# A change to a kernel

A Trainium2 kernel in Tile for eight cores. Each change is traced through the code before it is run; then its result is given, and at the end why.

## The inputs

From the reference program:

~~~python
D_MODEL = 1024
BATCH = 1
SEQ = 512
DEPTH = 2
POOL_WINDOWS = (2, 4, 8, 16)
POOL_GROUP = 128
POOL_WIDTH = POOL_GROUP * len(POOL_WINDOWS)
ATTN_HEADS = 8
HEAD_DIM = 64
ATTN_WIDTH = ATTN_HEADS * HEAD_DIM
MOBA_BLOCK = 256
MOBA_TOPK = 3
Q_CHUNK = 64
RNN_BLOCKS = 10
RNN_BLOCK = 128
RNN_WIDTH = RNN_BLOCKS * RNN_BLOCK
RNN_CONV = 4
RG_C = 8.0
D_FF = 2816
FFN_CONV = 3
EPS = 1e-6
NEG_INF = -1e30
N_EVEN = (DEPTH + 1) // 2
N_ODD = DEPTH // 2
kernel_name = "hybrid_pool_moba_rglru_convffn"
_drawn_inputs = setup_float32
def setup_float32(seed: int = 0) -> dict:
    key = jax.random.key(0)
    ks = jax.random.split(key, 24)
    f32 = jnp.float32
    nrm = lambda k, shape, s: jax.random.normal(k, shape, f32) * s
    u = jax.random.uniform(ks[16], (N_ODD, RNN_WIDTH), f32, minval=0.9, maxval=0.999)
    a0 = u ** (1.0 / RG_C)
    return {
        "x": nrm(ks[0], (BATCH, SEQ, D_MODEL), 1.0),
        "norm_mix": 1.0 + nrm(ks[1], (DEPTH, D_MODEL), 0.05),
        "norm_ffn": 1.0 + nrm(ks[2], (DEPTH, D_MODEL), 0.05),
        "pa_w_in": nrm(ks[3], (N_EVEN, D_MODEL, POOL_WIDTH + 3 * ATTN_WIDTH), D_MODEL ** -0.5),
        "pa_pool_w": nrm(ks[4], (N_EVEN, len(POOL_WINDOWS), POOL_GROUP, POOL_GROUP), POOL_GROUP ** -0.5),
        "pa_pool_scale": 1.0 + nrm(ks[5], (N_EVEN, POOL_WIDTH), 0.1),
        "pa_q_gain": 1.0 + nrm(ks[6], (N_EVEN, HEAD_DIM), 0.05),
        "pa_k_gain": 1.0 + nrm(ks[7], (N_EVEN, HEAD_DIM), 0.05),
        "pa_w_out": nrm(ks[8], (N_EVEN, POOL_WIDTH + ATTN_WIDTH, D_MODEL), (POOL_WIDTH + ATTN_WIDTH) ** -0.5),
        "rg_w_in": nrm(ks[9], (N_ODD, D_MODEL, 2 * RNN_WIDTH), D_MODEL ** -0.5),
        "rg_conv_w": nrm(ks[10], (N_ODD, RNN_CONV, RNN_WIDTH), RNN_CONV ** -0.5),
        "rg_conv_b": nrm(ks[11], (N_ODD, RNN_WIDTH), 0.01),
        "rg_w_a": nrm(ks[12], (N_ODD, RNN_BLOCKS, RNN_BLOCK, RNN_BLOCK), RNN_BLOCK ** -0.5),
        "rg_b_a": nrm(ks[13], (N_ODD, RNN_WIDTH), 0.01),
        "rg_w_x": nrm(ks[14], (N_ODD, RNN_BLOCKS, RNN_BLOCK, RNN_BLOCK), RNN_BLOCK ** -0.5),
        "rg_b_x": nrm(ks[15], (N_ODD, RNN_WIDTH), 0.01),
        "rg_lambda": jnp.log(a0) - jnp.log1p(-a0),
        "rg_w_out": nrm(ks[17], (N_ODD, RNN_WIDTH, D_MODEL), RNN_WIDTH ** -0.5),
        "ffn_w_in": nrm(ks[18], (DEPTH, D_MODEL, 2 * D_FF), D_MODEL ** -0.5),
        "ffn_conv_w": nrm(ks[19], (DEPTH, FFN_CONV, 2 * D_FF), FFN_CONV ** -0.5),
        "ffn_conv_b": nrm(ks[20], (DEPTH, 2 * D_FF), 0.01),
        "ffn_w_out": nrm(ks[21], (DEPTH, D_FF, D_MODEL), D_FF ** -0.5),
    }
def setup_float32(seed=0):
    import zlib
    import numpy as np
    out = dict(_drawn_inputs(seed))
    spreads = {}
    factors = {'pa_q_gain': 5.427,
     'pa_k_gain': 5.878,
     'rg_b_a': 64.0,
     'rg_b_x': 57.636,
     'ffn_conv_b': 5.215,
     'rg_conv_b': 2.929}
    for name, (base, spread) in spreads.items():
        noise = np.random.default_rng([zlib.crc32(name.encode()), seed]).standard_normal(out[name].shape)
        drawn = base * np.exp(spread * noise) if base else spread * noise
        out[name] = __import__('jax').numpy.asarray(drawn.astype(out[name].dtype))
    for name, factor in factors.items():
        out[name] = (out[name] * factor).astype(out[name].dtype)
    return out
def setup_inputs():
    return {k: jnp.asarray(v).astype(jnp.bfloat16) for k, v in setup_float32(0).items()}
~~~

## The kernel

This version passes the check below. Lines that stand in the diff are not repeated here, as marked.

~~~python
# ... lines 1 to 3 stand in the diff
BF = mybir.dt.bfloat16
F32 = mybir.dt.float32
I32 = mybir.dt.int32
A = mybir.AluOpType
F = mybir.ActivationFunctionType
AX = mybir.AxisListType
D = 1024
S = 512
KT = 8
FH = 352
# ... lines 14 to 38 stand in the diff
        _build(tc, ins, outs, es)
def _build(tc, ins, outs, es):
    nc = tc.nc
    V, ACT, PE, PL, SP = nc.vector, nc.scalar, nc.tensor, nc.gpsimd, nc.sync
    out = outs[0]
    C = es.enter_context(tc.sbuf_pool(name="const", bufs=1))
# ... lines 45 to 57 stand in the diff
    pidg = PL.partition_id()
    def dsl(p, mult, n, base=0):
# ... lines 60 to 80 stand in the diff
        SP.dma_start(
            out=win[:, :, dst:dst + 64],
            in_=wi[0, :, dsl(pid, 64, 64, src)].rearrange("(k p) c -> p k c", p=128),
# ... lines 84 to 112 stand in the diff
    wo = ins["pa_w_out"]
    SP.dma_start(out=wog[:], in_=wo[0, bass.ds(g0 * 128, 128), :])
    wcat = C.tile([128, D], BF, name="wcat")
    SP.dma_start(out=wcat[64:128, :], in_=wo[0, dsl(pid, 64, 64, 512), :])
    SP.dma_start(
        out=xresb[:],
        in_=ins["x"][0].rearrange("(j r t) (q c) -> r (t q) j c", j=4, r=8, q=8)[dsl(pid, 1, 1)].rearrange("o p j c -> (o p) j c"),
    )
    w1, w2 = [], []
    def load_ffn(l):
        a = C.tile([128, KT, 2 * FH], BF, name=f"w1_{l}")
        for h in range(2):
            SP.dma_start(
                out=a[:, :, h * FH:(h + 1) * FH],
                in_=ins["ffn_w_in"][l, :, dsl(pid, FH, FH, 2816 * h)].rearrange("(k p) c -> p k c", p=128),
            )
        b = C.tile([128, 3, D], BF, name=f"w2_{l}")
        SP.dma_start(out=b[:, 0:2, :], in_=ins["ffn_w_out"][l, 0:256, :].rearrange("(k p) c -> p k c", p=128))
        SP.dma_start(out=b[0:96, 2, :], in_=ins["ffn_w_out"][l, 256:352, :])
# ... lines 132 to 137 stand in the diff
            out=rwin[:, :, 256 * h:256 * h + 256],
            in_=ins["rg_w_in"][0, :, bass.ds(b0 * 128 + 1280 * (1 - h), 256)].rearrange("(k p) c -> p k c", p=128),
        )
    rwa = C.tile([128, 2, 2, 128], BF, name="rwa")
    for i, nm in enumerate(("rg_w_a", "rg_w_x")):
        SP.dma_start(
            out=rwa[:, i],
            in_=ins[nm].rearrange("o b c d -> (o b c) d")[rgc, :].rearrange("(b c) d -> c b d", b=2),
        )
    rwo = C.tile([128, 2, D], BF, name="rwo")
    SP.dma_start(out=rwo[:], in_=ins["rg_w_out"][0, rgc, :].rearrange("(b c) d -> c b d", b=2))
    load_ffn(1)
    NLE, GELU = "natural_log_exp_and_others", "gelu_apprx_tanh_and_others"
    ACT.preload_act_table_set(NLE)
    from concourse.masks import make_identity
    idf = C.tile([128, 128], F32, name="idf")
    make_identity(nc, idf[:])
    idb = C.tile([128, 128], BF, name="idb")
    V.tensor_copy(out=idb[:], in_=idf[:])
    mneg = C.tile([128, 128], BF, name="mneg")
    bd64 = C.tile([128, 128], BF, name="bd64")
# ... lines 159 to 168 stand in the diff
    V.memset(tiny[:], 1e-18)
    lnh = C.tile([128, 1], F32, name="lnh")
    V.memset(lnh[:], float(np.log(0.5)))
    onec = C.tile([128, 1], F32, name="onec")
# ... lines 173 to 180 stand in the diff
    for l in range(4):
        for c, (t0, n) in enumerate(CHUNKS):
            for j in range(n):
                RS[l, t0 + j] = RS[l - 2, t0 + j] if l > 1 else C.tile([128, 8, 128], BF, name=f"rs{l}_{t0 + j}")
            if l < 3:
                AG[l, c] = C.tile([128, 8, KT, n, 16], BF, name=f"ag{l}_{c}")
    FIN = {t: C.tile([128, D], BF, name=f"fin{t}") for t in range(4)}
    shared = [b[:] for b in [v for k, v in RS.items() if k[0] < 2] + list(AG.values()) + list(FIN.values())]
    nsem = 16 + 3 * NCH + 4
    cc = es.enter_context(tc.collective(replica_groups=[list(range(8))], shared_outs=shared, sems=nsem))
# ... lines 191 to 209 stand in the diff
        return t[:].bitcast(BF)
    def x_transpose(j):
        tp = ps("z", "tp0")
        tb = bfv(tp)
        for k in range(KT):
            PE.transpose(tb[:, 128 * k:128 * k + 128], x0[:, j, 128 * k:128 * k + 128], idb[:])
        tpv = tb.rearrange("p (k t) -> p k t", k=KT)
        V.tensor_copy(out=hT0[:, 0:4, 128 * j:128 * j + 128], in_=tpv[:, 0:4, :])
        ACT.activation(out=hT0[:, 4:8, 128 * j:128 * j + 128], in_=tpv[:, 4:8, :], func=F.Copy)
    def x_stat(j):
        junk = W.tile([128, D], BF, name="junk0")
        if j % 2 == 0:
            ACT.activation(out=junk[:], in_=x0[:, j, :], func=F.Square, accum_out=ss0[:, j, 0:1])
        else:
            V.scalar_tensor_tensor(out=junk[:], in0=x0[:, j, :], scalar=1.0, in1=x0[:, j, :], op0=A.mult, op1=A.mult, accum_out=ss0[:, j, 0:1])
    def x_rstd(c):
        t0, n = CHUNKS[c]
        t1 = t0 + n
# ... lines 228 to 293 stand in the diff
        PE.matmul(sc[:, q], idb[:], mneg[:], start=False, stop=True)
        st = W.tile([128, 4], F32, name="st", bufs=4)
        V.tensor_reduce(out=st[:, 0:1], in_=sc[:, 0:128 * nk], axis=AX.X, op=A.max, negate=True)
        pr = W.tile([128, S], BF, name="pr")
        ACT.activation(out=pr[:, 0:128 * nk], in_=sc[:, 0:128 * nk], func=F.Exp, bias=st[:, 0:1], accum_out=st[:, 1:2])
        V.reciprocal(out=st[:, 2:3], in_=st[:, 1:2])
        dg = W.tile([128, 128], BF, name="dg")
        V.tensor_scalar(out=dg[:], in0=idb[:], scalar1=st[:, 2:3], scalar2=None, op0=A.mult)
        at[j] = (pr, dg)
    def att_b(j):
        pr, dg = at[j]
        nk = j + 1
        pp = ps("z", "pp")
        for kb in range(nk):
            PE.matmul(pp[:, 128 * kb:128 * kb + 128], pr[:, 128 * kb:128 * kb + 128], dg[:], start=True, stop=True)
        prT = W.tile([128, S], BF, name="prT")
        V.tensor_copy(out=prT[:, 0:128 * nk], in_=pp[:, 0:128 * nk])
        at[j] = prT
    def att_c(j):
# ... lines 313 to 321 stand in the diff
        sem = next(sems)
        dst = RS[l, t]
        inc = cc.remote_dma_broadcast_einops(
            dst[:], pob[:], remote_sem=sem, rearrange="R (S t) (q c) -> S (t q) R c", sizes=dict(t=16, q=8, c=128)
        )
        cc.wait_inc(sem, inc, acquire=[dst[:]])
    def out_proj(l, c, lhs, wts):
        t0, n = CHUNKS[c]
        K = len(lhs)
# ... lines 331 to 337 stand in the diff
                yield 0.43 * (K - 1)
        for j in range(n):
            pob = W.tile([128, D], BF, name="pob", bufs=3)
            for h in range(2):
                po = pos[j, h]
                PE.matmul(po[:], lhs[K - 1][:, 128 * j:128 * j + 128], wts[K - 1][:, 512 * h:512 * h + 512], start=(K == 1), stop=True)
                if h == 0:
                    V.tensor_copy(out=pob[:, 0:512], in_=po[:])
                else:
                    ACT.activation(out=pob[:, 512:1024], in_=po[:], func=F.Copy)
            send_rs(l, t0 + j, pob)
            yield 0.43
# ... lines 350 to 356 stand in the diff
            t = t0 + j
            rp = nb[:, 128 * j:128 * j + 128]
            for r in range(8):
                PE.matmul(rp, idb[:], RS[l, t][:, r, :], start=(r == 0), stop=(r == 7))
            if last:
                xo = W.tile([128, 128], BF, name="xo")
                V.tensor_tensor(out=xo[:], in0=rp, in1=xres[:, t, :], op=A.add)
                sem = next(sems)
                inc = cc.remote_dma_broadcast_einops(
                    FIN[t][:], xo[:], remote_sem=sem, repeat="R (t q) c -> S (R t) (q c)", sizes=dict(t=16, q=8, c=128)
                )
                cc.wait_inc(sem, inc, acquire=[FIN[t][:]])
                SP.dma_start(out=out[0, 128 * t:128 * t + 128, :], in_=FIN[t][:])
            else:
# ... lines 371 to 399 stand in the diff
            in1=gv.unsqueeze(3).broadcast_to([128, KT, n, 16]),
            op=A.mult,
        )
# ... lines 403 to 451 stand in the diff
    def rg_in(l, c):
# ... lines 453 to 462 stand in the diff
                PE.matmul(zg[:, T * b:T * b + T], rwin[:, k, 256 + 128 * b:384 + 128 * b], h_rhs(l, c, k), start=(k == 0), stop=(k == KT - 1))
# ... lines 464 to 470 stand in the diff
        yield 0.43
        e = W.tile([128, 2, T], F32, name="e", bufs=1)
        V.scalar_tensor_tensor(out=e[:], in0=tri[:, 1], scalar=1.0, in1=xc[:], op0=A.add, op1=A.mult)
        th = W.tile([128, 2, T], F32, name="th", bufs=1)
        for b in range(2):
            ACT.activation(out=th[:, b, :], in_=tri[:, 0, b, :], func=F.Tanh, scale=sp4[:, b:b + 1], bias=sp4[:, b:b + 1])
        ge = W.tile([128, 2, T], BF, name="rge")
        ACT.activation(out=ge[:].rearrange("p b t -> p (b t)"), in_=zg[:, 0:2 * T], func=F.Gelu_apprx_tanh)
        ACT.preload_act_table_set(NLE)
        a_ = W.tile([128, 2, T], F32, name="a", bufs=1)
        for b in range(2):
            ACT.activation(out=a_[:, b, :], in_=tri[:, 0, b, :], func=F.Exp, scale=nsp4[:, b:b + 1], bias=nsp4[:, b:b + 1])
        m_ = W.tile([128, 2, T], F32, name="m", bufs=1)
        V.tensor_tensor(out=m_[:], in0=a_[:], in1=a_[:], op=A.mult)
        V.scalar_tensor_tensor(out=m_[:], in0=m_[:], scalar=1.0, in1=th[:], op0=A.add, op1=A.mult)
        ACT.activation(out=m_[:], in_=m_[:], func=F.Ln, bias=tiny[:])
        ACT.activation(out=m_[:], in_=m_[:], func=F.Exp, scale=0.5, bias=lnh[:])
        ACT.preload_act_table_set(GELU)
        V.tensor_tensor(out=e[:], in0=e[:], in1=m_[:], op=A.mult)
        ys = []
        for b in range(2):
            hsb = W.tile([128, T], F32, name=f"hsc{b}", bufs=2)
            init = 0.0 if c == 0 else hstate[b]
            V.tensor_tensor_scan(out=hsb[:], data0=a_[:, b, :], data1=e[:, b, :], initial=init, op0=A.mult, op1=A.add)
            hstate[b] = hsb[:, T - 1:T]
            y = W.tile([128, T], BF, name=f"yr{b}")
            V.tensor_tensor(out=y[:], in0=hsb[:], in1=ge[:, b, :], op=A.mult)
            ys.append(y[:])
        rg[c] = ys
    def rg_out(l, c):
        yield from out_proj(l, c, rg[c], [rwo[:, 0, :], rwo[:, 1, :]])
    def run(g):
        for _ in g:
            pass
    def merge(ag, ng, t=0.0):
        want = next(ng, None) if ng is not None else None
        for cost in ag:
            t += cost
            while want is not None and want <= t:
                want = next(ng, None)
        while want is not None:
            want = next(ng, None)
    x_transpose(0)
# ... lines 514 to 549 stand in the diff
        ACT.activation(out=wcat[0:64, 512 * h:512 * h + 512], in_=fp[0:64, :], func=F.Copy)
    run(out_proj(0, 0, [ycat[:, 0:256]], [wcat[:]]))
    att_a(2)
    att_a(3)
    vbp = ps("nb", "vbp")
    vbb = bfv(vbp)
    for k in range(KT):
        PE.transpose(vbb[:, 32 * k:32 * k + 32], vecB[:, 128 * k:128 * k + 128], idb[0:32, 0:32])
    V.tensor_copy(out=vtB[:], in_=vbb[:, 0:256].rearrange("p (k r) -> p k r", k=KT))
    V.tensor_copy(out=xres[:], in_=xresb[:])
    att_b(2)
    att_c(2)
    att_b(3)
    att_c(3)
    sp4 = C.tile([128, 2], F32, name="sp4")
    spt = C.tile([128, 4], F32, name="spt")
    lam = vtB[:, 0:2, 17]
    V.tensor_scalar(out=spt[:, 2:4], in0=lam, scalar1=-1.0, scalar2=None, op0=A.mult)
    V.tensor_tensor(out=spt[:, 0:2], in0=spt[:, 2:4], in1=lam, op=A.min)
    V.tensor_scalar(out=spt[:, 2:4], in0=spt[:, 2:4], scalar1=0.0, scalar2=None, op0=A.max)
    ACT.activation(out=spt[:, 0:2], in_=spt[:, 0:2], func=F.Exp)
    ACT.activation(out=spt[:, 0:2], in_=spt[:, 0:2], func=F.Ln, bias=onec[:])
    V.tensor_tensor(out=sp4[:], in0=spt[:, 0:2], in1=spt[:, 2:4], op=A.add)
    nsp4 = C.tile([128, 2], F32, name="nsp4")
    V.tensor_scalar(out=nsp4[:], in0=sp4[:], scalar1=-4.0, scalar2=None, op0=A.mult)
    V.tensor_scalar(out=sp4[:], in0=sp4[:], scalar1=4.0, scalar2=None, op0=A.mult)
    hb = C.tile([128, 2, 2], F32, name="hb")
    V.tensor_scalar(out=hb[:], in0=vtB[:, 0:2, 15:17], scalar1=0.5, scalar2=None, op0=A.mult)
    ACT.preload_act_table_set(GELU)
    merge(out_proj(0, 1, [ycat[:, 256:512]], [wcat[:]]), reduce_norm(0, 0), 0.0)
    merge(layer_ffn(1, 0, 0), reduce_norm(0, 1))
    merge(layer_ffn(1, 0, 1), reduce_norm(1, 0))
    for b in range(2):
        V.tensor_scalar(out=rwo[:, b, :], in0=rwo[:, b, :], scalar1=vtB[:, b, 18:19], scalar2=None, op0=A.mult)
    merge(rg_in(2, 0), reduce_norm(1, 1))
    run(rg_in(2, 1))
    run(rg_out(2, 0))
    merge(rg_out(2, 1), reduce_norm(2, 0))
    merge(layer_ffn(3, 1, 0), reduce_norm(2, 1))
    merge(layer_ffn(3, 1, 1), reduce_norm(3, 0))
    run(reduce_norm(3, 1))
~~~

## The check

Each version is built for the chip and then run in the instruction-level simulator with its race detector on. The run must end, and the outputs must be finite and agree with the reference within bounds. A version can fail by a data race, a semaphore race, a deadlock, NaN or inf, wrong values, a read of memory that it has not written, or a refusal by the build. The simulator fills memory that was never written with NaN and refuses most reads of bytes that still belong to an earlier tile. Tile gives a tile its slot at its first write; tiles of one tag take their slots in the order in which the code first writes them, while other ready work may be reordered; a deadlock over slots is found when the kernel is built.

## Change 1, to the kernel above

~~~diff
--- before.py
+++ after.py
@@ -1,3 +1,4 @@
+import ml_dtypes
 import numpy as np
 from concourse import mybir
 import concourse.bass as bass
@@ -14,25 +15,30 @@
 CHUNKS = [(0, 2), (2, 2)]
 EPS = 1e-6
 NEG = -1.0e30
+NOFF = (2.6, (3.4, 4.3), 7.4)
 def input_shard_spec():
     return {"ffn_w_out": (None, ("core_a", "core_b", "hbm"), None)}
 def _tables():
-    tab = np.zeros((8, 8, 512), np.float32)
-    inv = np.zeros((8, 512), np.float32)
+    tab = np.zeros((8, 5, 512), np.float32)
+    pm = np.zeros((8, 128, 4, 128), np.float32)
+    pos = np.arange(512)
+    s, t = np.arange(128)[:, None], np.arange(128)[None, :]
     for r in range(8):
         b0 = (5 * r) // 4
         n = 128 * b0 + np.arange(256)
         tab[r, 0, :256] = (n >= 160 * r) & (n < 160 * (r + 1))
+        tab[r, 1:3, :] = 2.0 ** (-(r + 1))
+        tab[r, 3, :] = (pos // 256) * 256
+        tab[r, 4, :] = pos % 256
         w = (2, 4, 8, 16)[r // 2]
-        tab[r, 1, :128] = float(w >= 4)
-        tab[r, 2, :128] = float(w >= 8)
-        tab[r, 3, :128] = float(w >= 16)
-        tab[r, 4:6, :] = 2.0 ** (-(r + 1))
-        pos = np.arange(512)
-        tab[r, 6, :] = (pos // 256) * 256
-        tab[r, 7, :] = pos % 256
-        inv[r] = 1.0 / np.minimum(pos + 1, w)
-    return tab, inv
+        inw = (s <= t) & (s > t - w)
+        pm[r, :, 0] = inw / w - (s == t)
+        pm[r, :, 1] = (s - 128 > t - w) / w
+        first = inw / np.minimum(t + 1.0, w) - (s == t)
+        hi = first.astype(ml_dtypes.bfloat16).astype(np.float32)
+        pm[r, :, 2] = hi
+        pm[r, :, 3] = first - hi
+    return tab, pm
 def kernel(tc, ins, outs):
     from contextlib import ExitStack
     with ExitStack() as es:
@@ -45,13 +51,12 @@
     W = es.enter_context(tc.sbuf_pool(name="work", bufs=2))
     P = es.enter_context(tc.psum_pool(name="ps", bufs=1))
     NCH = len(CHUNKS)
-    BUFS = {"z": 3, "po": 4, "nb": 1}
+    BUFS = {"z": 7, "nb": 1}
     def ps(tag, name):
         return P.tile([128, 512], F32, tag=tag, bufs=BUFS[tag], name=name)
-    tab_np, inv_np = _tables()
-    import ml_dtypes
+    tab_np, pm_np = _tables()
     tab = nc.inline_tensor(tab_np.astype(ml_dtypes.bfloat16), name="core_tab")
-    invt = nc.inline_tensor(inv_np, name="core_inv")
+    pmt = nc.inline_tensor(pm_np.astype(ml_dtypes.bfloat16), name="core_pool")
     ET = mybir.EngineType
     es.enter_context(tc.manual_schedule(engines={ET.PE, ET.Activation, ET.DVE}))
     pid = SP.partition_id()
@@ -60,21 +65,21 @@
         return bass.ds(p * mult + base, n)
     b0 = pid * 5 // 4
     g0 = pid // 2
-    b0g = pidg * 5 // 4
     g0g = pidg // 2
-    vecA = C.tile([32, 1024], BF, name="vecA")
+    vec0 = C.tile([2, 1024], BF, name="vec0")
+    vecG = C.tile([2, 128], BF, name="vecG")
     vecB = C.tile([32, 1024], BF, name="vecB")
-    V.memset(vecA[:], 0.0)
-    V.memset(vecB[:], 0.0)
+    PL.memset(vecB[:], 0.0)
     x0 = C.tile([128, 4, D], BF, name="x0")
     xv = ins["x"][0].rearrange("(j p) d -> p j d", p=128)
     xres = C.tile([128, 4, 128], F32, name="xres")
     xresb = C.tile([128, 4, 128], BF, name="xresb")
     SP.dma_start(out=x0[:, 0:1, :], in_=xv[:, 0:1, :])
     SP.dma_start(out=x0[:, 1:2, :], in_=xv[:, 1:2, :])
-    ACT.dma_start(out=vecA[0:2, :], in_=ins["norm_mix"][:, :])
-    ACT.dma_start(out=vecA[2:3, 0:64], in_=ins["pa_q_gain"][:, :])
-    ACT.dma_start(out=vecA[2:3, 64:128], in_=ins["pa_k_gain"][:, :])
+    ACT.dma_start(out=vec0[:], in_=ins["norm_mix"][:, :])
+    ACT.dma_start(out=vecG[0:1, 0:64], in_=ins["pa_q_gain"][:, :])
+    ACT.dma_start(out=vecG[0:1, 64:128], in_=ins["pa_k_gain"][:, :])
+    ACT.dma_start(out=vecB[0:2, :], in_=ins["norm_ffn"][:, :])
     win = C.tile([128, KT, 256], BF, name="win")
     wi = ins["pa_w_in"]
     for dst, src in ((0, 512), (64, 1024), (128, 0), (192, 1536)):
@@ -84,29 +89,26 @@
         )
     SP.dma_start(out=x0[:, 2:3, :], in_=xv[:, 2:3, :])
     SP.dma_start(out=x0[:, 3:4, :], in_=xv[:, 3:4, :])
-    PL.dma_start(out=vecA[3:6, 0:128], in_=tab[dsl(pidg, 1, 1), 1:4, 0:128].rearrange("o a b -> (o a) b"))
-    PL.dma_start(out=vecA[6:7, 0:128], in_=ins["pa_pool_scale"][:, bass.ds(g0g * 128, 128)])
     qT = C.tile([128, S], BF, name="qT")
     kT = C.tile([128, S], BF, name="kT")
-    PL.dma_start(out=qT[64:66, :], in_=tab[dsl(pidg, 1, 1), 4:6, :].rearrange("o a b -> (o a) b"))
-    PL.dma_start(out=kT[64:66, :], in_=tab[dsl(pidg, 1, 1), 6:8, :].rearrange("o a b -> (o a) b"))
-    invc = C.tile([64, S], F32, name="invc")
-    PL.dma_start(out=invc[:], in_=invt[dsl(pidg, 1, 1), :].broadcast_to([64, S]))
-    PL.dma_start(out=vecB[0:2, :], in_=ins["norm_ffn"][:, :])
-    PL.dma_start(
-        out=vecB[2:8, 0:768].rearrange("r (h c) -> r h c", h=2)[:, :, 0:FH],
-        in_=ins["ffn_conv_w"].rearrange("l k (h c) -> (l k) h c", h=2)[:, :, dsl(pidg, FH, FH)],
-    )
-    PL.dma_start(
-        out=vecB[8:10, 0:768].rearrange("r (h c) -> r h c", h=2)[:, :, 0:FH],
-        in_=ins["ffn_conv_b"].rearrange("l (h c) -> l h c", h=2)[:, :, dsl(pidg, FH, FH)],
-    )
+    PL.dma_start(out=qT[64:66, :], in_=tab[dsl(pidg, 1, 1), 1:3, :].rearrange("o a b -> (o a) b"))
+    PL.dma_start(out=kT[64:66, :], in_=tab[dsl(pidg, 1, 1), 3:5, :].rearrange("o a b -> (o a) b"))
+    PL.dma_start(out=vecG[1:2, :], in_=ins["pa_pool_scale"][:, bass.ds(g0g * 128, 128)])
+    pmat = C.tile([128, 4, 128], BF, name="pmat")
+    PL.dma_start(out=pmat[:], in_=pmt[dsl(pidg, 1, 1)].rearrange("o p a t -> (o p) a t"))
     rgc = bass.ds(b0 * 128, 256)
-    rgcg = bass.ds(b0g * 128, 256)
-    PL.dma_start(out=vecB[10:14, 0:256], in_=ins["rg_conv_w"][0, :, rgcg])
-    for i, nm in enumerate(("rg_conv_b", "rg_b_a", "rg_b_x", "rg_lambda")):
-        PL.dma_start(out=vecB[14 + i:15 + i, 0:256], in_=ins[nm][:, rgcg])
-    PL.dma_start(out=vecB[18:19, 0:256], in_=tab[dsl(pidg, 1, 1), 0, 0:256])
+    def load_vectors():
+        for c0, nm in ((2, "ffn_conv_w"), (8, "ffn_conv_b")):
+            src = ins[nm].rearrange("l k (h c) -> (l k) h c", h=2) if c0 == 2 else ins[nm].rearrange("l (h c) -> l h c", h=2)
+            n = 6 if c0 == 2 else 2
+            SP.dma_start(
+                out=vecB[c0:c0 + n, 0:768].rearrange("r (h c) -> r h c", h=2)[:, :, 0:FH],
+                in_=src[:, :, dsl(pid, FH, FH)],
+            )
+        SP.dma_start(out=vecB[10:14, 0:256], in_=ins["rg_conv_w"][0, :, rgc])
+        for i, nm in enumerate(("rg_conv_b", "rg_b_a", "rg_b_x", "rg_lambda")):
+            SP.dma_start(out=vecB[14 + i:15 + i, 0:256], in_=ins[nm][:, rgc])
+        SP.dma_start(out=vecB[18:19, 0:256], in_=tab[dsl(pid, 1, 1), 0, 0:256])
     pw = C.tile([64, 128], BF, name="pw")
     SP.dma_start(out=pw[:], in_=ins["pa_pool_w"].rearrange("o g c d -> (o g c) d")[dsl(pid, 64, 64), :])
     wog = C.tile([128, D], BF, name="wog")
@@ -132,6 +134,7 @@
         w1.append(a)
         w2.append(b)
     load_ffn(0)
+    load_vectors()
     rwin = C.tile([128, KT, 512], BF, name="rwin")
     for h in range(2):
         SP.dma_start(
@@ -159,10 +162,8 @@
     V.memset(bd64[:], 0.0)
     V.memset(bd64[0:64, 0:64], 1.0 / 64)
     V.memset(bd64[64:128, 64:128], 1.0 / 64)
-    epsm = C.tile([128, 128], F32, name="epsm")
-    V.memset(epsm[:], EPS)
-    onem = C.tile([128, 64], F32, name="onem")
-    V.memset(onem[:], 1.0)
+    epsI = C.tile([128, 128], F32, name="epsI")
+    V.tensor_scalar(out=epsI[:], in0=idf[:], scalar1=EPS, scalar2=None, op0=A.mult)
     epsc = C.tile([128, 1], F32, name="epsc")
     V.memset(epsc[:], EPS)
     tiny = C.tile([128, 1], F32, name="tiny")
@@ -173,8 +174,6 @@
     V.memset(onec[:], 1.0)
     magic = C.tile([128, 4], I32, name="magic")
     V.memset(magic[:], 0x5F3759DF)
-    PADU = 16
-    us = [C.tile([64, PADU + S], F32, name=f"us{i}") for i in range(5)]
     bd8 = C.tile([128, 16, 8], F32, name="bd8")
     RS = {}
     AG = {}
@@ -191,19 +190,15 @@
     sems = iter(cc.sems)
     PL.memset(mneg[:], 0.0)
     PL.affine_select(out=mneg[:], in_=mneg[:], compare_op=A.is_ge, fill=NEG, base=0, pattern=[[-1, 128]], channel_multiplier=1)
-    for u in us:
-        PL.memset(u[:, 0:PADU], 0.0)
     PL.memset(bd8[:], 1.0 / D)
     PL.affine_select(out=bd8[:], in_=bd8[:], compare_op=A.is_ge, fill=0.0, base=0, pattern=[[-8, 16], [0, 8]], channel_multiplier=1)
     PL.affine_select(out=bd8[:], in_=bd8[:], compare_op=A.is_ge, fill=0.0, base=7, pattern=[[8, 16], [0, 8]], channel_multiplier=-1)
     hT0 = C.tile([128, KT, S], BF, name="hT0")
-    vb = C.tile([128, S], BF, name="vb")
-    vn = C.tile([128, 4, 64], BF, name="vn")
+    uvn = C.tile([128, 4, 128], BF, name="uvn")
     ycat = C.tile([128, S], BF, name="ycat")
     ss0 = C.tile([128, 4, 4], F32, name="ss0")
-    dgv = C.tile([128, 4, 128], F32, name="dgv")
-    dgr = C.tile([128, 4, 128], F32, name="dgr")
-    vtA = C.tile([128, KT, 8], F32, name="vtA")
+    vt0 = C.tile([128, KT, 2], F32, name="vt0")
+    vtG = C.tile([128, 2], F32, name="vtG")
     vtB = C.tile([128, KT, 32], F32, name="vtB")
     halo = {}
     def bfv(t):
@@ -228,66 +223,45 @@
         V.tensor_scalar(out=ss0[:, t0:t1, 1], in0=ss0[:, t0:t1, 0], scalar1=1.0 / D, scalar2=EPS, op0=A.mult, op1=A.add)
         ACT.activation(out=ss0[:, t0:t1, 2], in_=ss0[:, t0:t1, 1], func=F.Ln)
         ACT.activation(out=ss0[:, t0:t1, 3], in_=ss0[:, t0:t1, 2], func=F.Exp, scale=-0.5)
-        for j in range(t0, t1):
-            V.tensor_scalar(out=dgv[:, j, :], in0=idf[:], scalar1=ss0[:, j, 1:2], scalar2=None, op0=A.mult)
-            V.tensor_scalar(out=dgr[:, j, :], in0=idf[:], scalar1=ss0[:, j, 3:4], scalar2=None, op0=A.mult)
-    def pa_in(c):
+    def pa_qk(c):
+        t0, n = CHUNKS[c]
+        a, b = 128 * t0, 128 * (t0 + n)
+        z = ps("z", "zqk")
+        for k in range(KT):
+            PE.matmul(z[:, 0:b - a], win[:, k, 0:128], hT0[:, k, a:b], start=(k == 0), stop=(k == KT - 1))
+        sq = W.tile([128, b - a], BF, name="sq")
+        ACT.activation(out=sq[:], in_=z[:, 0:b - a], func=F.Square)
+        return z, sq
+    def pa_uv(c):
+        t0, n = CHUNKS[c]
+        zuv = ps("z", "zuv")
+        for j in range(n):
+            t = t0 + j
+            for k in range(KT):
+                PE.matmul(zuv[:, 128 * j:128 * j + 128], hT0[:, k, 128 * t:128 * t + 128], win[:, k, 128:256], start=(k == 0), stop=(k == KT - 1))
+        return zuv
+    def pa_uv_out(c, zuv):
+        t0, n = CHUNKS[c]
+        for j in range(n):
+            V.tensor_scalar(out=uvn[:, t0 + j, :], in0=zuv[:, 128 * j:128 * j + 128], scalar1=ss0[:, t0 + j, 3:4], scalar2=None, op0=A.mult)
+    def pa_ms(c, z, sq):
         t0, n = CHUNKS[c]
         T = 128 * n
         a, b = 128 * t0, 128 * (t0 + n)
-        zs = []
-        for m in range(2):
-            z = ps("z", f"zin{m}")
-            for k in range(KT):
-                PE.matmul(z[:, 0:T], win[:, k, 128 * m:128 * m + 128], hT0[:, k, a:b], start=(k == 0), stop=(k == KT - 1))
-            zs.append(z)
-        return zs
-    def pa_mid(c, zs):
-        t0, n = CHUNKS[c]
-        T = 128 * n
-        a, b = 128 * t0, 128 * (t0 + n)
-        zqk, zuv = zs
-        sq = W.tile([128, T], BF, name="sq")
-        ACT.activation(out=sq[:], in_=zqk[:, 0:T], func=F.Square)
-        ACT.activation(out=vb[64:128, a:b], in_=zuv[64:128, 0:T], func=F.Copy)
-        rb = ps("po", "rb")
-        for j in range(n):
-            PE.matmul(rb[0:64, 128 * j:128 * j + 128], onem[:], dgr[:, t0 + j, :], start=True, stop=True)
-        vp = ps("po", "vp")
-        vpb = bfv(vp)
-        for j in range(n):
-            PE.transpose(vpb[:, 64 * j:64 * j + 64], vb[64:128, a + 128 * j:a + 128 * j + 128], idb[64:128, 64:128])
-        ms = ps("po", "ms")
+        ms = ps("z", "ms")
         PE.matmul(ms[:, 0:T], bd64[:], sq[:], start=True, stop=False)
         for j in range(n):
-            PE.matmul(ms[:, 128 * j:128 * j + 128], epsm[:], dgv[:, t0 + j, :], start=False, stop=(j == n - 1))
+            PE.matmul(ms[:, 128 * j:128 * j + 128], ss0[:, t0 + j, 1:2].broadcast_to([128, 128]), epsI[:], start=False, stop=(j == n - 1))
         rr = W.tile([128, T], F32, name="rr")
         ACT.activation(out=rr[:], in_=ms[:, 0:T], func=F.Ln)
         ACT.activation(out=rr[:], in_=rr[:], func=F.Exp, scale=-0.5)
-        rbs = W.tile([64, T], F32, name="rbs")
-        V.tensor_copy(out=rbs[:], in_=rb[0:64, 0:T])
-        V.tensor_tensor(out=us[0][:, PADU + a:PADU + b], in0=zuv[0:64, 0:T], in1=rbs[:], op=A.mult)
-        for j in range(n):
-            V.tensor_scalar(out=vn[:, t0 + j, :], in0=vpb[:, 64 * j:64 * j + 64], scalar1=ss0[:, t0 + j, 3:4], scalar2=None, op0=A.mult)
-        V.scalar_tensor_tensor(out=qT[0:64, a:b], in0=zqk[0:64, 0:T], scalar=vtA[0:64, 0, 2:3], in1=rr[0:64, :], op0=A.mult, op1=A.mult)
-        V.scalar_tensor_tensor(out=kT[0:64, a:b], in0=zqk[64:128, 0:T], scalar=vtA[64:128, 0, 2:3], in1=rr[64:128, :], op0=A.mult, op1=A.mult)
-    def pa_pool(c):
-        t0, n = CHUNKS[c]
-        T = 128 * n
-        a, b = 128 * t0, 128 * (t0 + n)
-        o = PADU
-        pt = W.tile([64, T], F32, name="pt")
-        PL.tensor_tensor(out=us[1][:, o + a:o + b], in0=us[0][:, o + a:o + b], in1=us[0][:, o + a - 1:o + b - 1], op=A.add)
-        for i, sh in ((1, 2), (2, 4), (3, 8)):
-            PL.tensor_scalar(out=pt[:], in0=us[i][:, o + a - sh:o + b - sh], scalar1=vtA[0:64, 0, 2 + i:3 + i], scalar2=0.0, op0=A.mult, op1=A.add)
-            PL.tensor_tensor(out=us[i + 1][:, o + a:o + b], in0=us[i][:, o + a:o + b], in1=pt[:], op=A.add)
-        PL.tensor_tensor(out=pt[:], in0=us[4][:, o + a:o + b], in1=invc[:, a:b], op=A.mult)
-        PL.tensor_tensor(out=ycat[0:64, a:b], in0=pt[:], in1=us[0][:, o + a:o + b], op=A.subtract)
+        V.scalar_tensor_tensor(out=qT[0:64, a:b], in0=z[0:64, 0:T], scalar=vtG[0:64, 0:1], in1=rr[0:64, :], op0=A.mult, op1=A.mult)
+        V.scalar_tensor_tensor(out=kT[0:64, a:b], in0=z[64:128, 0:T], scalar=vtG[64:128, 0:1], in1=rr[64:128, :], op0=A.mult, op1=A.mult)
     at = {}
     def att_a(j):
         nk = j + 1
         q = slice(128 * j, 128 * j + 128)
-        sc = ps("po", "sc")
+        sc = ps("z", "sc")
         if j:
             PE.matmul(sc[:, 0:128 * j], qT[0:66, q], kT[0:66, 0:128 * j], start=True, stop=True)
         PE.matmul(sc[:, q], qT[0:66, q], kT[0:66, q], start=True, stop=False)
@@ -313,9 +287,15 @@
         prT = at[j]
         nk = j + 1
         av = ps("z", "av")
+        if j == 0:
+            PE.matmul(av[0:64, 0:128], uvn[:, 0, 0:64], pmat[:, 2, :], start=True, stop=False)
+            PE.matmul(av[0:64, 0:128], uvn[:, 0, 0:64], pmat[:, 3, :], start=False, stop=True)
+        else:
+            PE.matmul(av[0:64, 0:128], uvn[:, j, 0:64], pmat[:, 0, :], start=True, stop=False)
+            PE.matmul(av[0:64, 0:128], uvn[:, j - 1, 0:64], pmat[:, 1, :], start=False, stop=True)
         for kb in range(nk):
-            PE.matmul(av[64:128, 0:128], vn[:, kb, :], prT[:, 128 * kb:128 * kb + 128], start=(kb == 0), stop=(kb == nk - 1))
-        ACT.activation(out=ycat[64:128, 128 * j:128 * j + 128], in_=av[64:128, 0:128], func=F.Copy)
+            PE.matmul(av[64:128, 0:128], uvn[:, kb, 64:128], prT[:, 128 * kb:128 * kb + 128], start=(kb == 0), stop=(kb == nk - 1))
+        ACT.activation(out=ycat[:, 128 * j:128 * j + 128], in_=av[:, 0:128], func=F.Copy)
     def h_rhs(l, c, k):
         return AG[l - 1, c][:, :, k, :, :].rearrange("p r j t -> p j r t")
     def send_rs(l, t, pob):
@@ -331,7 +311,7 @@
         pos = {}
         for j in range(n):
             for h in range(2):
-                po = pos[j, h] = ps("po", "po")
+                po = pos[j, h] = ps("z", "po")
                 for i in range(K - 1):
                     PE.matmul(po[:], lhs[i][:, 128 * j:128 * j + 128], wts[i][:, 512 * h:512 * h + 512], start=(i == 0), stop=False)
             if K > 1:
@@ -350,7 +330,7 @@
     def reduce_norm(l, c):
         t0, n = CHUNKS[c]
         last = l == 3
-        yield 1.6
+        yield NOFF[0]
         nb = ps("nb", "nb")
         ss = W.tile([128, n], F32, name="ss")
         for j in range(n):
@@ -371,29 +351,30 @@
                 V.tensor_tensor(out=xres[:, t, :], in0=rp, in1=xres[:, t, :], op=A.add)
                 junk = W.tile([128, 128], BF, name="junk")
                 ACT.activation(out=junk[:], in_=xres[:, t, :], func=F.Square, accum_out=ss[:, j:j + 1])
-            yield (2.4, 3.6)[j]
+            yield NOFF[1][j]
         if last:
             return
         sp = nb[:, 256:256 + n]
         PE.matmul(sp, bd8[:].rearrange("p a b -> p (a b)"), ss[:], start=True, stop=True)
         nt = W.tile([128, 4, n], F32, name="nt")
         v, y, t = nt[:, 0, :], nt[:, 1, :], nt[:, 2, :]
-        V.tensor_scalar(out=v, in0=sp, scalar1=EPS, scalar2=None, op0=A.add)
-        V.tensor_single_scalar(out=nt[:, 3, :].bitcast(I32), in_=v.bitcast(I32), scalar=1, op=A.logical_shift_right)
-        V.tensor_tensor(out=y.bitcast(I32), in0=magic[:, 0:n], in1=nt[:, 3, :].bitcast(I32), op=A.subtract)
+        ACT.activation(out=v, in_=sp, func=F.Identity, bias=epsc[:])
+        PL.tensor_single_scalar(out=nt[:, 3, :].bitcast(I32), in_=v.bitcast(I32), scalar=1, op=A.logical_shift_right)
+        PL.tensor_tensor(out=y.bitcast(I32), in0=magic[:, 0:n], in1=nt[:, 3, :].bitcast(I32), op=A.subtract)
         for it in range(2):
-            V.tensor_tensor(out=t, in0=y, in1=y, op=A.mult)
-            V.scalar_tensor_tensor(out=t, in0=t, scalar=-0.5, in1=v, op0=A.mult, op1=A.mult)
-            V.scalar_tensor_tensor(out=y, in0=t, scalar=1.5, in1=y, op0=A.add, op1=A.mult)
+            PL.tensor_tensor(out=t, in0=y, in1=y, op=A.mult)
+            PL.tensor_tensor(out=t, in0=t, in1=v, op=A.mult)
+            PL.tensor_scalar(out=t, in0=t, scalar1=-0.5, scalar2=1.5, op0=A.mult, op1=A.add)
+            PL.tensor_tensor(out=y, in0=t, in1=y, op=A.mult)
         hn = W.tile([128, n, 128], BF, name="hn")
         for j in range(n):
-            V.tensor_scalar(out=hn[:, j, :], in0=xres[:, t0 + j, :], scalar1=nt[:, 1, j:j + 1], scalar2=None, op0=A.mult)
-        yield 5.6
+            ACT.activation(out=hn[:, j, :], in_=xres[:, t0 + j, :], func=F.Copy, scale=nt[:, 1, j:j + 1])
+        yield NOFF[2]
         tb = nb[:, 384:512].bitcast(BF)
         for j in range(n):
             PE.transpose(tb[:, 128 * j:128 * j + 128], hn[:, j, :], idb[:])
         hs = W.tile([128, KT, n, 16], BF, name="hs")
-        gv = (vtB[:, :, 0:1], vtA[:, :, 1:2], vtB[:, :, 1:2])[l]
+        gv = (vtB[:, :, 0:1], vt0[:, :, 1:2], vtB[:, :, 1:2])[l]
         V.tensor_tensor(
             out=hs[:],
             in0=tb.rearrange("p (j t q) -> p q j t", j=n, q=8),
@@ -403,49 +384,66 @@
         sem = next(sems)
         inc = cc.remote_dma_broadcast_einops(AG[l, c][:], hs[:], remote_sem=sem, repeat="R p k j t -> S p R k j t")
         cc.wait_inc(sem, inc, acquire=[AG[l, c][:]])
-    def in_tile(l, c, wsb, c0, m, H, key, tag="z"):
+    def in_tile(l, c, wsb, c0, m, H, key):
         t0, n = CHUNKS[c]
         T = 128 * n
-        z = ps(tag, "z")
+        z = ps("z", "z")
         for k in range(KT):
             PE.matmul(z[0:m, H:H + T], wsb[:, k, c0:c0 + m], h_rhs(l, c, k), start=(k == 0), stop=(k == KT - 1))
-        if H:
-            if c == 0:
-                V.memset(z[0:m, 0:H], 0.0)
-            else:
-                V.tensor_copy(out=z[0:m, 0:H], in_=halo[key][0:m, 0:H])
-            if c + 1 < NCH:
-                if key not in halo:
-                    halo[key] = C.tile([128, 4], F32, name="halo_" + key)
-                V.tensor_copy(out=halo[key][0:m, 0:H], in_=z[0:m, T:T + H])
+        if c == 0:
+            V.memset(z[0:m, 0:H], 0.0)
+        else:
+            V.tensor_copy(out=z[0:m, 0:H], in_=halo[key][0:m, 0:H])
         return z
-    def conv(z, m, T, taps, wcol, bcol, dst):
-        tm = W.tile([128, T], F32, name="tm", bufs=3)
-        ACT.activation(out=tm[0:m, :], in_=z[0:m, taps - 1:taps - 1 + T], func=F.Identity, scale=wcol(taps - 1), bias=bcol)
+    def save_halo(c, z, m, H, key):
+        t0, n = CHUNKS[c]
+        T = 128 * n
+        if c + 1 < NCH:
+            halo[key] = C.tile([128, 4], F32, name="halo_" + key)
+            V.tensor_copy(out=halo[key][0:m, 0:H], in_=z[0:m, T:T + H])
+    def conv_head(z, m, T, taps, w, b):
+        tm = W.tile([128, T], F32, name="tm", bufs=4)
+        ACT.activation(out=tm[0:m, :], in_=z[0:m, taps - 1:taps - 1 + T], func=F.Identity, scale=w(taps - 1), bias=b)
+        return tm
+    def conv_pair(zs, tms, dsts, m, T, taps, ws):
         for i in range(taps - 2, -1, -1):
-            o = dst if i == 0 else tm[0:m, :]
-            V.scalar_tensor_tensor(out=o, in0=z[0:m, i:i + T], scalar=wcol(i), in1=tm[0:m, :], op0=A.mult, op1=A.add)
+            for z, tm, d, w in zip(zs, tms, dsts, ws):
+                o = d if i == 0 else tm[0:m, :]
+                V.scalar_tensor_tensor(out=o, in0=z[0:m, i:i + T], scalar=w(i), in1=tm[0:m, :], op0=A.mult, op1=A.add)
     def layer_ffn(l, f, c):
         t0, n = CHUNKS[c]
         T = 128 * n
         r = 2 + 3 * f
         ys = []
+        def gate(mi, m, d, eng):
+            ge = W.tile([128, T], BF, name="ge")
+            ACT.activation(out=ge[0:m, :], in_=d[1][0:m, :], func=F.Gelu_apprx_tanh)
+            y = W.tile([128, T], BF, name=f"y{mi}")
+            eng.tensor_tensor(out=y[0:m, :], in0=ge[0:m, :], in1=d[0][0:m, :], op=A.mult)
+            ys.append(y[0:m, :])
+        prev = None
         for mi in range(3):
             m = 128 if mi < 2 else 96
-            res = []
+            zs, tms, ws = [], [], []
             for h in range(2):
+                kk = mi + 3 * h
+                ws.append(lambda i, kk=kk: vtB[0:m, kk, r + i:r + i + 1])
                 z = in_tile(l, c, w1[f], h * FH + 128 * mi, m, 2, f"f{f}_{mi}_{h}")
-                d = W.tile([128, T], BF, name=f"cv{h}", bufs=2)
-                kk = mi + 3 * h
-                conv(z, m, T, 3, lambda i: vtB[0:m, kk, r + i:r + i + 1], vtB[0:m, kk, 8 + f:9 + f], d[0:m, :])
-                res.append(d)
-                if h == 1:
-                    ge = W.tile([128, T], BF, name="ge")
-                    ACT.activation(out=ge[0:m, :], in_=res[1][0:m, :], func=F.Gelu_apprx_tanh)
-                    y = W.tile([128, T], BF, name=f"y{mi}")
-                    V.tensor_tensor(out=y[0:m, :], in0=ge[0:m, :], in1=res[0][0:m, :], op=A.mult)
-                    ys.append(y[0:m, :])
-                yield 0.86
+                zs.append(z)
+                tms.append(conv_head(z, m, T, 3, ws[h], vtB[0:m, kk, 8 + f:9 + f]))
+                if h == 0:
+                    yield 0.95
+            ds = [W.tile([128, T], BF, name=f"cv{h}", bufs=3) for h in range(2)]
+            conv_pair(zs, tms, [d[0:m, :] for d in ds], m, T, 3, ws)
+            for h in range(2):
+                save_halo(c, zs[h], m, 2, f"f{f}_{mi}_{h}")
+            if prev:
+                gate(*prev, PL)
+            prev = (mi, m, ds)
+            if mi < 2:
+                yield 0.95
+        gate(*prev, V)
+        yield 0.95
         yield from out_proj(l, c, ys, [w2[f][:, 0, :], w2[f][:, 1, :], w2[f][0:96, 2, :]])
     hstate = {}
     rg = {}
@@ -453,10 +451,18 @@
         t0, n = CHUNKS[c]
         T = 128 * n
         xc = W.tile([128, 2, T], BF, name="xc")
+        zs, tms, ws = [], [], []
         for b in range(2):
+            ws.append(lambda i, b=b: vtB[:, b, 10 + i:11 + i])
             z = in_tile(l, c, rwin, 128 * b, 128, 3, f"r{b}")
-            conv(z, 128, T, 4, lambda i: vtB[:, b, 10 + i:11 + i], vtB[:, b, 14:15], xc[:, b, :])
-            yield 0.86
+            zs.append(z)
+            tms.append(conv_head(z, 128, T, 4, ws[b], vtB[:, b, 14:15]))
+            if b == 0:
+                yield 0.95
+        conv_pair(zs, tms, [xc[:, b, :] for b in range(2)], 128, T, 4, ws)
+        for b in range(2):
+            save_halo(c, zs[b], 128, 3, f"r{b}")
+        yield 0.95
         zg = ps("z", "zgate")
         for b in range(2):
             for k in range(KT):
@@ -464,7 +470,7 @@
             yield 0.86
         tri = W.tile([128, 2, 2, T], F32, name="tri", bufs=1)
         for b in range(2):
-            z = ps("po", "zri")
+            z = ps("z", "zri")
             for i in range(2):
                 PE.matmul(z[:, T * i:T * i + T], rwa[:, i, b, :], xc[:, b, :], start=True, stop=True)
                 ACT.activation(out=tri[:, i, b, :], in_=z[:, T * i:T * i + T], func=F.Tanh, scale=0.5, bias=hb[:, b, i:i + 1])
@@ -514,36 +520,43 @@
     va = ps("nb", "va")
     vab = bfv(va)
     for k in range(KT):
-        PE.transpose(vab[:, 32 * k:32 * k + 32], vecA[:, 128 * k:128 * k + 128], idb[0:32, 0:32])
-    V.tensor_copy(out=vtA[:], in_=vab[:, 0:256].rearrange("p (k r) -> p k r", k=KT)[:, :, 0:8])
-    for k in range(KT):
-        V.tensor_scalar(out=win[:, k, :], in0=win[:, k, :], scalar1=vtA[:, k, 0:1], scalar2=None, op0=A.mult)
-    V.tensor_scalar(out=vtA[0:64, 0, 2:3], in0=vtA[0:64, 0, 2:3], scalar1=0.125, scalar2=None, op0=A.mult)
+        PE.transpose(vab[:, 2 * k:2 * k + 2], vec0[:, 128 * k:128 * k + 128], idb[0:2, 0:2])
+    V.tensor_copy(out=vt0[:], in_=vab[:, 0:16].rearrange("p (k r) -> p k r", k=KT))
     x_transpose(1)
     x_stat(0)
     x_stat(1)
-    z0 = pa_in(0)
+    for i in range(4):
+        wq = win[:, :, 64 * i:64 * i + 64]
+        V.tensor_tensor(out=wq, in0=wq, in1=vt0[:, :, 0:1].broadcast_to([128, KT, 64]), op=A.mult)
+    vg = ps("nb", "vg")
+    vgb = bfv(vg)
+    PE.transpose(vgb[:, 0:2], vecG[:], idb[0:2, 0:2])
+    V.tensor_copy(out=vtG[:], in_=vgb[:, 0:2])
+    V.tensor_scalar(out=vtG[0:64, 0:1], in0=vtG[0:64, 0:1], scalar1=0.125, scalar2=None, op0=A.mult)
     x_rstd(0)
-    pa_mid(0, z0)
-    pa_pool(0)
+    z0, sq0 = pa_qk(0)
+    zuv0 = pa_uv(0)
     x_transpose(2)
+    pa_ms(0, z0, sq0)
+    pa_uv_out(0, zuv0)
     x_transpose(3)
+    att_a(0)
+    att_a(1)
     x_stat(2)
     x_stat(3)
-    att_a(0)
-    att_a(1)
-    z1 = pa_in(1)
+    z1, sq1 = pa_qk(1)
+    att_b(0)
+    att_b(1)
+    zuv1 = pa_uv(1)
+    att_c(0)
+    att_c(1)
     x_rstd(1)
-    att_b(0)
-    att_c(0)
-    att_b(1)
-    pa_mid(1, z1)
-    pa_pool(1)
-    att_c(1)
+    pa_ms(1, z1, sq1)
+    pa_uv_out(1, zuv1)
     pwp = ps("nb", "pwp")
     PE.transpose(bfv(pwp)[:, 0:64], pw[:], idb[0:64, 0:64])
     pwt = C.tile([128, 64], BF, name="pwt")
-    V.tensor_scalar(out=pwt[:], in0=bfv(pwp)[:, 0:64], scalar1=vtA[:, 0, 6:7], scalar2=None, op0=A.mult)
+    V.tensor_scalar(out=pwt[:], in0=bfv(pwp)[:, 0:64], scalar1=vtG[:, 1:2], scalar2=None, op0=A.mult)
     for h in range(2):
         fp = ps("z", f"fold{h}")
         PE.matmul(fp[0:64, :], pwt[:], wog[:, 512 * h:512 * h + 512], start=True, stop=True)
~~~

### Trace

**Step 1. The diff in order.**
- Imports and `NOFF`: `ml_dtypes` moves to the top; the merge offsets become a global.
- `_tables`: `tab` shrinks to 5 rows; `inv` becomes `pm`, (8,128,4,128).
- Pools: tags `z` 3 and `po` 4 become `z` 7; `nb` stays 1.
- Vectors: `vecA` splits into `vec0` [2,1024] and `vecG` [2,128]. Most `vecB` loads move to SP, and its memset moves to PL. `pmat` is loaded; `invc` goes.
- Constants: `epsI` replaces `epsm`; `onem`, `us`, `vb`, `vn`, `dgv`, `dgr` and `vtA` go; `uvn`, `vt0` and `vtG` come.
- `pa_in`, `pa_mid` and `pa_pool` become `pa_qk`, `pa_uv`, `pa_uv_out` and `pa_ms`; pooling moves into `att_c`.
- `reduce_norm`: the Newton steps go to PL, the eps add and `hn` to ACT.
- Convolutions become paired; halos are saved late; two gates go to PL; `cv` has 3 buffers and `tm` 4.
- The opening sequence is reordered.

**Step 2. Table rows.** Rows 1 and 2 hold the slope, row 3 the block position, row 4 the remainder. `qT[64:66]` takes `1:3`, `kT[64:66]` takes `3:5`, and the mask is row 0. These match the former rows 4:6, 6:8 and 0 of the old code, where `vecB[18:19]` also took row 0. Values such as 256 and 255 are exact in bf16.

**Step 3. Does the pooling matrix give the old result?** `av[0:64]` is the sum over s of u[s,c]·pm[s,t]. For w=16, t=0 of block 1: slot 0 gives s=0 the weight 1/16−1 = −0.9375, and slot 1 gives s=113..127 the weight 1/16, since s−128 > −16. That is 15 earlier tokens plus the current one, less u. Block 0 uses `first` with divisor min(t+1,w), split into `hi` and the remainder, and both are summed. At t=127 slot 1 is empty because s−128 > 111 never holds. u is now rounded to bf16 in `uvn`, a small rounding beside the bf16 `ycat` that followed already.

**Step 4. Column order in `uvn`.** `win` holds u at 128:192 (src 0) and v at 192:256 (src 1536). `rhs=win[:, k, 128:256]` therefore leaves u in `uvn[...,0:64]` and v in `64:128`, the slices that `att_c` names. The old `ycat` also had pool below and attention above.

**Step 5. Two groups in one bank of `av`.** Could `start=True` on `av[64:128]` clear the pool group? The Trainium skill's PSUM page limits the clear to the quadrants written: 0–1 against 2–3. The pool group has also finished by then. In `zuv`, the j=1 group's start clears bits of the j=0 columns, but their data stays and nothing more is added to them.

**Step 6. Narrow transposes.** `vab[:, 2*k:2*k+2]` is two bf16 elements at byte 4k, an aligned word, and `vgb[:, 0:2]` starts at 0, so both halves land properly. Each input has two partitions, with `idb[0:2, 0:2]`. `vec0` is filled by one DMA; `vecG` row 0 by two halves and row 1 by the pool scale. No unwritten byte is transposed.

**Step 7. Readers of the renamed vectors.** `vtG[:,0]` has q gain in 0..63, scaled by 0.125 before `pa_ms(0)`, and k gain in 64..127. `vtG[:,1:2]` feeds `pwt`. `vt0[:,:,1:2]` is the layer-1 norm. `vecB` rows 0:2, 2:8, 8:10, 10:14, 14:18 and 18 are all loaded, with the remainder from the memset. `load_vectors()` stands before the `vbp` transposes. `rgc` uses `b0` from SP's `pid`, and the loads run on SP.

**Step 8. The eps term.** The stationary operand is `ss0[:, t, 1:2].broadcast_to([128, 128])`, the moving one `epsI`. Output[m,t] = sum over k of ss0[k]·EPS·I[k,t] = EPS·ss0[t], the old value. Both are fp32 in SBUF; the partition dimension is unaffected, and the zero step is along the partition. `x_rstd(c)` writes `ss0` first for both chunks.

**Step 9. Slots of `z` in the opening.** In order: 1 tp0, 2 tp0, 3 zqk0, 4 zuv0, 5 tp0, 6 ms0, 7 tp0, 8 sc0, 9 sc1, 10 zqk1, 11 pp0, 12 pp1, 13 zuv1, 14 av0, 15 av1, 16 ms1, 17 fold0.
- Number 3 is last read in `pa_ms(0)`, before number 7.
- Number 4 is read by `pa_uv_out(0)`, also before 7.
- Number 10 lives until the `kT` write in `pa_ms(1)`. Numbers 10 to 16 make exactly seven, and fold0 follows that read.
- Number 13 is read before 17.

No write needs a slot whose last reader stands later on the ordered engines.

**Step 10. Slots later.** In `layer_ffn`, two `z` tiles live until `save_halo`, then two more; `out_proj` then holds four. `rg_in` holds two, then `zg` with two `zri`. All stay under seven. `nb` users go va, vg, pwp, vbp, then one per drained `reduce_norm`. Seven plus one is eight banks.

**Step 11. Work tiles.** `pr`, `dg` and `prT` each have two live for j=0,1, consumed before j=2. For `cv0`, mi=1 writes its tile while mi=0's awaits its gate: two live of three. `tm` has two live of four. `ys` gets gate 0 during mi=1, gate 1 during mi=2, gate 2 after: the order `out_proj` expects.

**Step 12. Closures and halos.** `ws` binds `kk=kk` or `b=b`; `m` is read late but used within its own trip. At c=0, `save_halo` copies columns T:T+H, 256:258 of 258, the last H values; at c=1 it copies nothing. `conv_pair` never writes `z`, so saving after it loses nothing. Each key makes one tile, at c=0.

**Step 13. Operands on PL.** The GPSIMD page bars PSUM. `v` is first moved by ACT from `sp` into `nt`, and the gate reads `ge` and `cv`, all SBUF. The Newton step is algebraically unchanged. The shift is `PL.tensor_single_scalar(... op=A.logical_shift_right)` on int32. The Trainium skill does not say whether GpSimd takes a shift, so this stays open. The int32 subtract gives a seed only, so fp32 rounding would not matter. Different Q7 cores are no concern, since each op stays on its own partitions and Tile adds waits.

**Step 14. ACT operands.** `func=F.Copy, scale=nt[:, 1, j:j+1]` uses a per-partition scale, which the ScalarE page allows on an ACTIVATE; identity and copy lie in every table set. The `Identity` bias `epsc` is [128,1].

**Step 15. Weighing.** Arithmetic, slots and banks all close. The tightest count is the seven live `z` tiles in step 9, closed by the `kT` write standing before `fp = ps("z", ...)`. The one open point is the int32 shift on PL, which could be refused by the build. The riskiest new access is `uvn[:, j - 1, 0:64]`, closed by `pa_uv_out` running before each `att_c`. The forecast is a pass, with a build refusal as the likeliest alternative.

Verdict before the run: it passes the check (chance of passing: 70 in 100).

### Result

The version was refused by the build.

~~~text
AssertionError: tensor_scalar on nc.gpsimd: op0=logical_shift_right and op1=bypass must each be one of bypass, add, subtract, mult, max, min, is_equal, is_gt, is_ge, is_le, is_lt, the Pool engine's TENSOR_SCALAR op set (neuron-cc: NCC_IXCG966 "Instruction engine check failed (Pool)"; a bit-vector op pair is a Vector-engine-only form there, NCC_IBIR766). not_equal and the bit-vector ops run on nc.vector.tensor_scalar; divide, pow, mod and abs_max on neither engine's tensor_scalar
~~~

## Trying a fix

Step 13 left this open. The refused `tensor_scalar` with `logical_shift_right` is the only such line, `PL.tensor_single_scalar` in `reduce_norm`. The shift has to run on VectorE, as the message says; the remaining PL operations there use only subtract, mult and add, which its list contains.

~~~diff
--- before.py
+++ after.py
@@ -360,5 +360,5 @@
         v, y, t = nt[:, 0, :], nt[:, 1, :], nt[:, 2, :]
         ACT.activation(out=v, in_=sp, func=F.Identity, bias=epsc[:])
-        PL.tensor_single_scalar(out=nt[:, 3, :].bitcast(I32), in_=v.bitcast(I32), scalar=1, op=A.logical_shift_right)
+        V.tensor_single_scalar(out=nt[:, 3, :].bitcast(I32), in_=v.bitcast(I32), scalar=1, op=A.logical_shift_right)
         PL.tensor_tensor(out=y.bitcast(I32), in0=magic[:, 0:n], in1=nt[:, 3, :].bitcast(I32), op=A.subtract)
         for it in range(2):
~~~

The shift returns to the engine and form that the passing kernel used. Its input `v` comes from an ACT instruction written just before it, so the ordered V queue waits on nothing later, and no tile or slot is added. The remaining risk is a second refusal that this one hid, such as the int32 subtract on PL, the zero-step stationary operand or the Copy with a per-partition scale. A pass is more likely. Chance of passing: 72 in 100.

The patched version passed the check.

The run confirms that the shift was the fault and that none of the second refusals named in the forecast was hidden behind it; the patched version was not run on a chip. The patch cures the fault. It gives up one line of the move to PL: the chain now crosses from ACT to V and then to PL. Moving the following `subtract` to V as well would serve too, but would undo one line more.

## Why change 1 failed

What decides the case is the Pool engine's op set for `tensor_scalar`, which comes from the message. A single-scalar shift is checked there with `op1=bypass`, while the kernel is being built, before any slot, order or value matters. In the passing kernel the same shift ran on V, where the message allows the bit-vector ops, and that protected it.

On a chip. The build refuses this version, so no program exists and nothing reaches a chip.

The trace in hindsight. Step 13 reached and quoted the right line, then left its legality open. The error is the weighing in step 15, which carried that unsettled question into a forecast of a pass.

The diff itself showed the risk. It moves the line from V to PL, and it rewrites the following `V.scalar_tensor_tensor` calls into `PL.tensor_tensor` and `PL.tensor_scalar`, so the operations were not treated as interchangeable between the engines. Every arithmetic call that the printed code before the change issued on PL used only `add`, `mult` or `subtract`; it printed no bit-vector op on PL. The printed code does not list the Pool set, so the refusal needed knowledge of that rule.

A recount bears out the conclusion of step 9: seventeen `z` tiles up to fold0, and numbers 10 to 16 make seven. Step 15's "seven live `z` tiles" overstates that: the code reads 11 and 12 for the last time in `att_b`, and 14 and 15 in `att_c`, so when 16 is written only 10, 13 and 16 still have a reader to come. Seven is the number of slots taken in turn, and they suffice, as the build and run of the patched version agree. No second fault showed.

To carry over. When a change moves an instruction from the Vector engine to GpSimd, check its ALU operation against the Pool engine's own set, not only its operands' memory; a shift or other bit-vector op in `tensor_scalar` is refused there.
